# Relocating the vector engine's scratch for the SSM output-map products during the attention head loop

A Trainium2 kernel in raw Bass, reviewed for correctness before it was run.

## The reference

~~~python
import math
import jax, jax.numpy as jnp
from jax import lax
import numpy as np
D_MODEL = 1024
BATCH = 1
SEQ = 256
DEPTH = 2
HEAD_DIM = 64
D_MIX = D_MODEL
SSM_WIDTH = D_MIX // 4
SSM_CH = 16
SSM_GROUPS = SSM_WIDTH // SSM_CH
SSM_STATE = 64
ATTN_HEADS = (D_MIX - SSM_WIDTH) // (2 * HEAD_DIM)
MLA_HEADS = ATTN_HEADS
MLA_NOPE = HEAD_DIM
MLA_ROPE = HEAD_DIM // 2
MLA_V = HEAD_DIM
MLA_Q_RANK = 192
MLA_KV_RANK = 128
NSA_HEADS = ATTN_HEADS
NSA_KV_HEADS = 2
NSA_REP = NSA_HEADS // NSA_KV_HEADS
NSA_DIM = HEAD_DIM
CMP_BLOCK = 32
CMP_STRIDE = 16
SEL_BLOCK = 64
SEL_TOPN = 8
WINDOW = 256
REL_BUCKETS = 32
REL_MAX_DIST = 128
XATTN_HEADS = 4
XATTN_DIM = D_MODEL // XATTN_HEADS
MEM_TOKENS = 256
FF_DENSE = 2816
N_EXPERTS = 8
TOP_K = 2
FF_EXPERT = 3584
Q_BLOCK = 128
ROPE_THETA = 10000.0
EPS = 1e-6
NEG_INF = -1e30
FORCE = 1e9
N_DENSE = (DEPTH + 1) // 2
N_MOE = DEPTH // 2
MLA_WIDTH = MLA_HEADS * MLA_V
NSA_WIDTH = NSA_HEADS * NSA_DIM
IN_SPLITS = (SSM_WIDTH, MLA_Q_RANK, MLA_KV_RANK, MLA_ROPE, NSA_HEADS * NSA_DIM,
             6 * NSA_KV_HEADS * NSA_DIM, 3 * NSA_HEADS)
IN_COLS = sum(IN_SPLITS)
kernel_name = "hymba_s5_mla_nsa_moe_trunk"
def rmsnorm(x, g):
    xf = x.astype(jnp.float32)
    y = xf * lax.rsqrt(jnp.mean(xf * xf, axis=-1, keepdims=True) + EPS)
    return (y * g.astype(jnp.float32)).astype(x.dtype)
def softmax32(s):
    return jax.nn.softmax(s.astype(jnp.float32), axis=-1)
def t5_bucket(dist):
    n = jnp.maximum(dist, 0)
    exact = REL_BUCKETS // 2
    nf = jnp.maximum(n, exact).astype(jnp.float32)
    large = exact + (jnp.log(nf / exact) / math.log(REL_MAX_DIST / exact)
                     * (REL_BUCKETS - exact)).astype(jnp.int32)
    return jnp.where(n < exact, n, jnp.minimum(large, REL_BUCKETS - 1))
def rope_tables(seq, dim):
    pos = jnp.arange(seq, dtype=jnp.float32)
    inv = 1.0 / (ROPE_THETA ** (jnp.arange(0, dim, 2, dtype=jnp.float32) / dim))
    ang = pos[:, None] * inv[None, :]
    return jnp.cos(ang), jnp.sin(ang)
def apply_rope(x, cos, sin):
    half = x.shape[-1] // 2
    xf = x.astype(jnp.float32)
    x1, x2 = xf[..., :half], xf[..., half:]
    return jnp.concatenate([x1 * cos - x2 * sin, x2 * cos + x1 * sin], axis=-1).astype(x.dtype)
def _cplx_combine(e1, e2):
    a1r, a1i, b1r, b1i = e1
    a2r, a2i, b2r, b2i = e2
    ar = a2r * a1r - a2i * a1i
    ai = a2r * a1i + a2i * a1r
    br = a2r * b1r - a2i * b1i + b2r
    bi = a2r * b1i + a2i * b1r + b2i
    return (ar, ai, br, bi)
def ssm_mixer(u, a_re, a_im, b_re, b_im, c_re, c_im, d, log_dt, w_glu):
    f32 = jnp.float32
    bsz, seq, _ = u.shape
    ug = u.astype(f32).reshape(bsz, seq, SSM_GROUPS, SSM_CH)
    dt = jnp.exp(log_dt.astype(f32))[:, None]
    lr, li = a_re.astype(f32), a_im.astype(f32)
    mag = jnp.exp(lr * dt)
    ab_r, ab_i = mag * jnp.cos(li * dt), mag * jnp.sin(li * dt)
    den = lr * lr + li * li
    nr = ab_r - 1.0
    f_r = (nr * lr + ab_i * li) / den
    f_i = (ab_i * lr - nr * li) / den
    br, bi = b_re.astype(f32), b_im.astype(f32)
    bb_r = f_r[..., None] * br - f_i[..., None] * bi
    bb_i = f_r[..., None] * bi + f_i[..., None] * br
    bu_r = jnp.einsum('bsgc,gpc->bsgp', ug, bb_r)
    bu_i = jnp.einsum('bsgc,gpc->bsgp', ug, bb_i)
    a_r = jnp.broadcast_to(ab_r, bu_r.shape)
    a_i = jnp.broadcast_to(ab_i, bu_r.shape)
    _, _, h_r, h_i = lax.associative_scan(_cplx_combine, (a_r, a_i, bu_r, bu_i), axis=1)
    y = (jnp.einsum('bsgp,gcp->bsgc', h_r, c_re.astype(f32))
         - jnp.einsum('bsgp,gcp->bsgc', h_i, c_im.astype(f32))
         + d.astype(f32).reshape(SSM_GROUPS, SSM_CH) * ug)
    y = jax.nn.gelu(y.reshape(bsz, seq, SSM_WIDTH)).astype(u.dtype)
    return y * jax.nn.sigmoid(y @ w_glu)
def mla_mixer(cq, ckv, kr, q_norm, w_uq, kv_norm, w_ukv, cos, sin):
    bsz, seq, _ = cq.shape
    q = (rmsnorm(cq, q_norm) @ w_uq).reshape(bsz, seq, MLA_HEADS, MLA_NOPE + MLA_ROPE)
    q_nope = q[..., :MLA_NOPE]
    q_rope = apply_rope(q[..., MLA_NOPE:], cos[:, None, :], sin[:, None, :])
    kv = (rmsnorm(ckv, kv_norm) @ w_ukv).reshape(bsz, seq, MLA_HEADS, MLA_NOPE + MLA_V)
    k_nope, v = kv[..., :MLA_NOPE], kv[..., MLA_NOPE:]
    k_rope = apply_rope(kr, cos, sin)
    scale = (MLA_NOPE + MLA_ROPE) ** -0.5
    kpos = jnp.arange(seq)
    def block(i):
        qs = i * Q_BLOCK
        qn = lax.dynamic_slice_in_dim(q_nope, qs, Q_BLOCK, axis=1)
        qr = lax.dynamic_slice_in_dim(q_rope, qs, Q_BLOCK, axis=1)
        s = (jnp.einsum('bqhd,bkhd->bhqk', qn, k_nope)
             + jnp.einsum('bqhr,bkr->bhqk', qr, k_rope)).astype(jnp.float32) * scale
        t = qs + jnp.arange(Q_BLOCK)
        s = jnp.where(kpos[None, :] <= t[:, None], s, NEG_INF)
        p = softmax32(s).astype(v.dtype)
        return jnp.einsum('bhqk,bkhd->bqhd', p, v)
    o = lax.map(block, jnp.arange(seq // Q_BLOCK))
    return o.transpose(1, 0, 2, 3, 4).reshape(bsz, seq, MLA_WIDTH)
def nsa_compress(k, pe, w1, w2):
    bsz, seq, g, dh = k.shape
    ratio = CMP_BLOCK // CMP_STRIDE
    n_chunk = seq // CMP_STRIDE
    nbc = n_chunk - ratio + 1
    ch = k.reshape(bsz, n_chunk, CMP_STRIDE, g, dh)
    blocks = jnp.concatenate([ch[:, j:j + nbc] for j in range(ratio)], axis=2)
    blocks = blocks + pe[None, None, :, None, :]
    flat = blocks.transpose(0, 1, 3, 2, 4).reshape(bsz, nbc, g, CMP_BLOCK * dh)
    return jax.nn.gelu(flat @ w1) @ w2
def nsa_mixer(q, kv, gate_logits, cmp_pe, cmp_w1, cmp_w2, rel_bias):
    f32 = jnp.float32
    bsz, seq, _ = q.shape
    G, R, dh = NSA_KV_HEADS, NSA_REP, NSA_DIM
    dt = q.dtype
    q = q.reshape(bsz, seq, G, R, dh)
    kv = kv.reshape(bsz, seq, 6, G, dh)
    k_cr, v_cr, k_sl, v_sl, k_wn, v_wn = [kv[:, :, j] for j in range(6)]
    gates = jax.nn.sigmoid(gate_logits.astype(f32)).reshape(bsz, seq, 3, G, R).astype(dt)
    k_c = nsa_compress(k_cr, cmp_pe[0], cmp_w1[0], cmp_w2[0])
    v_c = nsa_compress(v_cr, cmp_pe[1], cmp_w1[1], cmp_w2[1])
    nbc = k_c.shape[1]
    nbs = seq // SEL_BLOCK
    n_sel = min(SEL_TOPN, nbs)
    c_end = jnp.arange(nbc) * CMP_STRIDE + CMP_BLOCK - 1
    ci = jnp.arange(nbc)[:, None]
    sj = jnp.arange(nbs)[None, :]
    overlap = ((ci * CMP_STRIDE <= sj * SEL_BLOCK + SEL_BLOCK - 1)
               & (ci * CMP_STRIDE + CMP_BLOCK - 1 >= sj * SEL_BLOCK)).astype(f32)
    k_sb = k_sl.reshape(bsz, nbs, SEL_BLOCK, G, dh).transpose(0, 3, 1, 2, 4)
    v_sb = v_sl.reshape(bsz, nbs, SEL_BLOCK, G, dh).transpose(0, 3, 1, 2, 4)
    pad = ((0, 0), (WINDOW, 0), (0, 0), (0, 0))
    k_wp = jnp.pad(k_wn, pad)
    v_wp = jnp.pad(v_wn, pad)
    rb_h = rel_bias.astype(f32)
    rb_grn = rb_h.reshape(REL_BUCKETS, G, R).transpose(1, 2, 0)
    b_ix = jnp.arange(bsz)[:, None, None, None]
    g_ix = jnp.arange(G)[None, :, None, None]
    gi5 = jnp.arange(G)[None, :, None, None, None]
    ri5 = jnp.arange(R)[None, None, :, None, None]
    scale = dh ** -0.5
    span = Q_BLOCK + WINDOW
    def head_bias(dist):
        return rb_h[t5_bucket(dist)].reshape(*dist.shape, G, R).transpose(2, 3, 0, 1)
    def block(i):
        qs = i * Q_BLOCK
        t = qs + jnp.arange(Q_BLOCK)
        qb = lax.dynamic_slice_in_dim(q, qs, Q_BLOCK, axis=1)
        gb = lax.dynamic_slice_in_dim(gates, qs, Q_BLOCK, axis=1)
        dist_c = t[:, None] - c_end[None, :]
        ok_c = dist_c >= 0
        s_c = jnp.einsum('bqgrd,bngd->bgrqn', qb, k_c).astype(f32) * scale + head_bias(dist_c)
        p_c = softmax32(jnp.where(ok_c, s_c, NEG_INF)) * ok_c.any(-1)[:, None].astype(f32)
        o_c = jnp.einsum('bgrqn,bngd->bqgrd', p_c.astype(dt), v_c)
        imp = jnp.einsum('bgrqn,nm->bgqm', p_c, overlap)
        cur = t // SEL_BLOCK
        forced = (sj == 0) | (sj == cur[:, None]) | (sj == cur[:, None] - 1)
        future = sj * SEL_BLOCK > t[:, None]
        imp = jnp.where(forced, FORCE, jnp.where(future, -FORCE, imp))
        _, idx = lax.top_k(imp, n_sel)
        k_g = k_sb[b_ix, g_ix, idx].reshape(bsz, G, Q_BLOCK, n_sel * SEL_BLOCK, dh)
        v_g = v_sb[b_ix, g_ix, idx].reshape(bsz, G, Q_BLOCK, n_sel * SEL_BLOCK, dh)
        kpos = (idx[..., None] * SEL_BLOCK + jnp.arange(SEL_BLOCK)).reshape(bsz, G, Q_BLOCK, n_sel * SEL_BLOCK)
        dist_s = t[:, None] - kpos
        bias_s = rb_grn[gi5, ri5, t5_bucket(dist_s)[:, :, None]]
        s_s = jnp.einsum('bqgrd,bgqmd->bgrqm', qb, k_g).astype(f32) * scale + bias_s
        p_s = softmax32(jnp.where((dist_s >= 0)[:, :, None], s_s, NEG_INF))
        o_s = jnp.einsum('bgrqm,bgqmd->bqgrd', p_s.astype(dt), v_g)
        k_w = lax.dynamic_slice_in_dim(k_wp, qs, span, axis=1)
        v_w = lax.dynamic_slice_in_dim(v_wp, qs, span, axis=1)
        kpos_w = qs - WINDOW + jnp.arange(span)
        dist_w = t[:, None] - kpos_w[None, :]
        ok_w = (dist_w >= 0) & (dist_w < WINDOW) & (kpos_w >= 0)[None, :]
        s_w = jnp.einsum('bqgrd,blgd->bgrql', qb, k_w).astype(f32) * scale + head_bias(dist_w)
        p_w = softmax32(jnp.where(ok_w, s_w, NEG_INF))
        o_w = jnp.einsum('bgrql,blgd->bqgrd', p_w.astype(dt), v_w)
        o = (gb[:, :, 0][..., None] * o_c + gb[:, :, 1][..., None] * o_s
             + gb[:, :, 2][..., None] * o_w)
        return o.reshape(bsz, Q_BLOCK, G * R * dh)
    o = lax.map(block, jnp.arange(seq // Q_BLOCK))
    return o.transpose(1, 0, 2, 3).reshape(bsz, seq, NSA_WIDTH)
def cross_attn(h, mem, g_x, g_mem, wq, wkv, wo):
    bsz, seq, _ = h.shape
    m = mem.shape[1]
    q = (rmsnorm(h, g_x) @ wq).reshape(bsz, seq, XATTN_HEADS, XATTN_DIM)
    kv = (rmsnorm(mem, g_mem) @ wkv).reshape(bsz, m, 2, XATTN_HEADS, XATTN_DIM)
    k, v = kv[:, :, 0], kv[:, :, 1]
    s = jnp.einsum('bshd,bmhd->bhsm', q, k).astype(jnp.float32) * XATTN_DIM ** -0.5
    p = softmax32(s).astype(v.dtype)
    o = jnp.einsum('bhsm,bmhd->bshd', p, v).reshape(bsz, seq, XATTN_HEADS * XATTN_DIM)
    return o @ wo
def swiglu(x, wg, wu, wd):
    return (jax.nn.silu(x @ wg) * (x @ wu)) @ wd
def moe_swiglu(x, router, wg, wu, wd):
    bsz, seq, d = x.shape
    xt = x.reshape(-1, d)
    logits = (xt @ router).astype(jnp.float32)
    top_v, top_i = lax.top_k(logits, TOP_K)
    w = jax.nn.softmax(top_v, axis=-1)
    comb = jnp.sum(jax.nn.one_hot(top_i, N_EXPERTS, dtype=jnp.float32) * w[..., None], axis=1)
    comb = comb.astype(xt.dtype)
    out = jnp.zeros_like(xt)
    for e in range(N_EXPERTS):
        out = out + comb[:, e:e + 1] * swiglu(xt, wg[e], wu[e], wd[e])
    return out.reshape(bsz, seq, d)
def setup_inputs(seed: int = 0) -> dict:
    key = jax.random.key(seed)
    ks = iter(jax.random.split(key, 48))
    f32 = jnp.float32
    L, G, P, C = DEPTH, SSM_GROUPS, SSM_STATE, SSM_CH
    def nrm(shape, scale):
        return jax.random.normal(next(ks), shape, f32) * scale
    def gain(shape):
        return 1.0 + nrm(shape, 0.02)
    return {
        "x": nrm((BATCH, SEQ, D_MODEL), 1.0),
        "mem": nrm((BATCH, MEM_TOKENS, D_MODEL), 1.0),
        "w_in": nrm((L, D_MODEL, IN_COLS), D_MODEL ** -0.5),
        "w_out": nrm((L, D_MIX, D_MODEL), D_MIX ** -0.5),
        "mix_norm": gain((L, D_MODEL)),
        "out_norm": gain((L, D_MIX)),
        "ssm_a_re": -0.5 + nrm((L, G, P), 0.01),
        "ssm_a_im": jnp.pi * jnp.arange(P, dtype=f32) + nrm((L, G, P), 0.01),
        "ssm_b_re": nrm((L, G, P, C), C ** -0.5),
        "ssm_b_im": nrm((L, G, P, C), C ** -0.5),
        "ssm_c_re": nrm((L, G, C, P), P ** -0.5),
        "ssm_c_im": nrm((L, G, C, P), P ** -0.5),
        "ssm_d": nrm((L, SSM_WIDTH), 1.0),
        "ssm_log_dt": jax.random.uniform(next(ks), (L, G), f32, math.log(1e-3), math.log(1e-1)),
        "ssm_w_glu": nrm((L, SSM_WIDTH, SSM_WIDTH), SSM_WIDTH ** -0.5),
        "mla_q_norm": gain((L, MLA_Q_RANK)),
        "mla_w_uq": nrm((L, MLA_Q_RANK, MLA_HEADS * (MLA_NOPE + MLA_ROPE)), MLA_Q_RANK ** -0.5),
        "mla_kv_norm": gain((L, MLA_KV_RANK)),
        "mla_w_ukv": nrm((L, MLA_KV_RANK, MLA_HEADS * (MLA_NOPE + MLA_V)), MLA_KV_RANK ** -0.5),
        "nsa_cmp_pe": nrm((L, 2, CMP_BLOCK, NSA_DIM), 0.1),
        "nsa_cmp_w1": nrm((L, 2, CMP_BLOCK * NSA_DIM, NSA_DIM), (CMP_BLOCK * NSA_DIM) ** -0.5),
        "nsa_cmp_w2": nrm((L, 2, NSA_DIM, NSA_DIM), NSA_DIM ** -0.5),
        "rel_bias": nrm((REL_BUCKETS, NSA_HEADS), 0.5),
        "xattn_norm": gain((L, D_MODEL)),
        "mem_norm": gain((L, D_MODEL)),
        "xattn_wq": nrm((L, D_MODEL, XATTN_HEADS * XATTN_DIM), D_MODEL ** -0.5),
        "xattn_wkv": nrm((L, D_MODEL, 2 * XATTN_HEADS * XATTN_DIM), D_MODEL ** -0.5),
        "xattn_wo": nrm((L, XATTN_HEADS * XATTN_DIM, D_MODEL), D_MODEL ** -0.5),
        "ffn_norm": gain((L, D_MODEL)),
        "dense_w_gate": nrm((N_DENSE, D_MODEL, FF_DENSE), D_MODEL ** -0.5),
        "dense_w_up": nrm((N_DENSE, D_MODEL, FF_DENSE), D_MODEL ** -0.5),
        "dense_w_down": nrm((N_DENSE, FF_DENSE, D_MODEL), FF_DENSE ** -0.5),
        "moe_router": nrm((N_MOE, D_MODEL, N_EXPERTS), D_MODEL ** -0.5),
        "moe_w_gate": nrm((N_MOE, N_EXPERTS, D_MODEL, FF_EXPERT), D_MODEL ** -0.5),
        "moe_w_up": nrm((N_MOE, N_EXPERTS, D_MODEL, FF_EXPERT), D_MODEL ** -0.5),
        "moe_w_down": nrm((N_MOE, N_EXPERTS, FF_EXPERT, D_MODEL), FF_EXPERT ** -0.5),
        "final_norm": gain((D_MODEL,)),
    }
def reference(x, mem, w_in, w_out, mix_norm, out_norm, ssm_a_re, ssm_a_im, ssm_b_re, ssm_b_im,
              ssm_c_re, ssm_c_im, ssm_d, ssm_log_dt, ssm_w_glu, mla_q_norm, mla_w_uq, mla_kv_norm,
              mla_w_ukv, nsa_cmp_pe, nsa_cmp_w1, nsa_cmp_w2, rel_bias, xattn_norm, mem_norm, xattn_wq,
              xattn_wkv, xattn_wo, ffn_norm, dense_w_gate, dense_w_up, dense_w_down, moe_router,
              moe_w_gate, moe_w_up, moe_w_down, final_norm):
    seq = x.shape[1]
    cos, sin = rope_tables(seq, MLA_ROPE)
    offsets = np.cumsum(IN_SPLITS)[:-1].tolist()
    o1 = SSM_WIDTH
    o2 = SSM_WIDTH + MLA_WIDTH
    h = x
    for l in range(DEPTH):
        proj = rmsnorm(h, mix_norm[l]) @ w_in[l]
        u, cq, ckv, kr, nq, nkv, ngate = jnp.split(proj, offsets, axis=-1)
        y_ssm = ssm_mixer(u, ssm_a_re[l], ssm_a_im[l], ssm_b_re[l], ssm_b_im[l], ssm_c_re[l],
                          ssm_c_im[l], ssm_d[l], ssm_log_dt[l], ssm_w_glu[l])
        y_mla = mla_mixer(cq, ckv, kr, mla_q_norm[l], mla_w_uq[l], mla_kv_norm[l], mla_w_ukv[l], cos, sin)
        y_nsa = nsa_mixer(nq, nkv, ngate, nsa_cmp_pe[l], nsa_cmp_w1[l], nsa_cmp_w2[l], rel_bias)
        g = out_norm[l]
        y = jnp.concatenate([rmsnorm(y_ssm, g[:o1]), rmsnorm(y_mla, g[o1:o2]),
                             rmsnorm(y_nsa, g[o2:])], axis=-1)
        h = h + y @ w_out[l]
        h = h + cross_attn(h, mem, xattn_norm[l], mem_norm[l], xattn_wq[l], xattn_wkv[l], xattn_wo[l])
        hn = rmsnorm(h, ffn_norm[l])
        if l % 2 == 0:
            h = h + swiglu(hn, dense_w_gate[l // 2], dense_w_up[l // 2], dense_w_down[l // 2])
        else:
            h = h + moe_swiglu(hn, moe_router[l // 2], moe_w_gate[l // 2], moe_w_up[l // 2],
                               moe_w_down[l // 2])
    return rmsnorm(h, final_norm)
_drawn_inputs = setup_inputs
def setup_inputs(seed=0):
    import zlib
    import numpy as np
    out = dict(_drawn_inputs(seed))
    spreads = {}
    factors = {'ssm_a_re': 23.238,
     'mla_q_norm': 3.098,
     'xattn_norm': 8.0,
     'mem_norm': 8.0,
     'final_norm': 7.202,
     'ffn_norm': 3.914}
    for name, (base, spread) in spreads.items():
        noise = np.random.default_rng([zlib.crc32(name.encode()), seed]).standard_normal(out[name].shape)
        drawn = base * np.exp(spread * noise) if base else spread * noise
        out[name] = __import__('jax').numpy.asarray(drawn.astype(out[name].dtype))
    for name, factor in factors.items():
        out[name] = (out[name] * factor).astype(out[name].dtype)
    return out
~~~

## The kernel before

This version failed with a data race:

~~~text
RaceCondition: Single-core race (core 0)
WRITE(pt) without proper synchronization with prior op WRITE(pt) which is DVE instruction #134, but this WRITE is only synchronized with DVE instructions through #126.
Prior Instruction I-9598 : DVE TensorTensor out=[dt.float32@pt_set:[[1024, 128], [1, 256]]] in=[dt.float32@lp_set+6949:[[7205, 128], [1, 256]], dt.float32@small_set+360:[[512, 128], [1, 8], [0, 32]]] op=AluOpType.mult 
Current Instruction I-7050 : ACT Activation wait:S[mm_done_0]>=32 out=[dt.float32@pt_set:[[1024, 128], [1, 384]]] in=[dt.float32@bank4_set:[[512, 128], [1, 384]], 0, 1, 0] func=ActivationFunctionType.Copy  update:S[act_drained_0]++1
~~~

Parts that the change does not touch are left out, as marked.

~~~python
import math
from contextlib import ExitStack
import concourse.bass as bass
from concourse import mybir
import numpy as np
ALU = mybir.AluOpType
ACT = mybir.ActivationFunctionType
AX = mybir.AxisListType
F32 = mybir.dt.float32
F32R = mybir.dt.float32r
U32 = mybir.dt.uint32
I32 = mybir.dt.int32
P = 128
D = 1024
KD = D // P
T = 256
TT = T // P
L = 2
NH = 6
HD = 64
NOPE, ROPE = 64, 32
QK = NOPE + ROPE
NCMP = 15
CSTRIDE = 16
NPAIR = 16
XH = 4
FD, FE = 2816, 3584
NE = 8
PIECE = 256
DENSE_PIECES, MOE_PIECES = FD // PIECE, FE // PIECE
EPS = 1e-6
NEG = -1e30
BUCKETS, MAX_DIST = 32, 128
RING = 6
SLOT = 2048
COMMON = 27
DENSE_CHUNKS = 3 * DENSE_PIECES
MOE_CHUNKS = 3 * MOE_PIECES
LAYER_CHUNKS = COMMON + DENSE_CHUNKS
assert LAYER_CHUNKS % RING == 0 and MOE_CHUNKS % RING == 0
CHUNKS = LAYER_CHUNKS + COMMON + NE * MOE_CHUNKS
MOE_FIRST = LAYER_CHUNKS + COMMON
LP = {}
# ... lines 44 to 48 left out
LPW = _at
C_MIX, C_OUT, C_XN, C_MEM, C_FFN = 0, 8, 16, 24, 32
C_ARE, C_AIM, C_LDT, C_D, C_KVN, C_QN, C_PE = 40, 48, 56, 64, 66, 67, 69
assert C_PE + 2 * NPAIR == LP["cols"][1]
CS = {}
# ... lines 54 to 58 left out
CSW = _at
ROT = 5
JOBS = []
COLUMN_BANKS = {"hT0": 5, "hT1": 6, "hT2": 7, "hT3": 4}
# ... lines 63 to 76 left out
HEADS = 18
LEAD = 3
MEM_FIRST, MEM_VALUES = 7, 11
MEMK = {2: 0, 6: 1, 10: 2, 14: 3}
STATES = {1: 3, 3: 4, 5: 5, 7: 6, 9: 7}
STATES_OUT = {1: (0, 1), 4: (2, 3), 8: (4, 5), 13: (6, 7)}
PAIR_ORDER = (0, 3, 1, 4, 2, 5)
# ... lines 84 to 131 left out
NAMES = [j[0] for j in JOBS]
assert len(set(NAMES)) == len(NAMES)
DRAINS = {e: [j[0] for j in JOBS if j[1] == e] for e in ("act", "dve")}
PLAIN = [j[0] for j in JOBS if j[2] is None]
INDEX_STEPS = 18
SUM_ORDER = (2, 0, 3, 1)
MOE_COUNTS = {"onehot": 2, "gathered": NE, "xe": NE, "oh_t": 1, "oh": 1, "silu": NE * MOE_PIECES, "hid": NE * MOE_PIECES,
# ... lines 139 to 149 left out
def trunk(nc, x, firsts, mem, weights, lparams, consts, onehot, relb, fgain, out, scratch, biasline, routed, expert_out, mem_cols):
    with ExitStack() as ctx:
        place = {}
        def sb(name, shape, dt=F32):
            place[name] = (nc.sbuf_base + 31) // 32 * 32
            return ctx.enter_context(nc.sbuf_tensor(name, shape, dt))
        def over(name, shape, of, at=0):
            return nc.alloc_sbuf_tensor_at(name, shape, F32R, offset=place[of] + 4 * at)
        def sem(name):
            return ctx.enter_context(nc.semaphore(name))
# ... lines 160 to 180 left out
        kc = attn[:, 3 * NH * T:4 * NH * T].rearrange("p (a b n) -> p a b n", a=2, b=3)
        pt = sb("pt", [P, 2, 512])
        xk = sb("xk", [P, KD, T])
        xv = sb("xv", [P, TT, D])
# ... lines 185 to 203 left out
        htu = over("htu", [P, 2, 512], "big", 1024)
        htl = over("htl", [P, 2, 512], "pt")
        colr = over("colr", [P, KD, T], "col")
        bigr = over("bigr", [P, KD, T], "big")
# ... lines 208 to 248 left out
        HALF = SLOT // 2
# ... lines 250 to 257 left out
        tmpd = w1f[:, 0:1024].rearrange("p (a n) -> p a n", a=4)
        tmpdf = w1f[:, 0:1024]
        tmpp = w1f[:, 1024:2048].rearrange("p (a n) -> p a n", a=4)
        kcf = kc[:, :, :, :].rearrange("p a b n -> p (a b n)")
# ... lines 262 to 285 left out
        banks = [ctx.enter_context(nc.psum_tensor(f"bank{i}", [P, 512], F32)) for i in range(8)]
# ... lines 287 to 546 left out
        N = MOE_PIECES
# ... lines 548 to 1083 left out
        def _(pe):
# ... lines 1085 to 1174 left out
            for l in range(L):
                xh = columns[l]
                if l == 0:
# ... lines 1178 to 1180 left out
                    pe.wait_ge(p_dve, 1)
                    mm(banks[3][0:NH, 0:384], pt[0:33, 1, 0:NH], pt[0:33, 0, 0:384], start=True, stop=True).then_inc(p_pe, 1)
                    for _ in range(6):
                        pe.transpose(banks[5][:, 0:P], ident, ident)
# ... lines 1185 to 1196 left out
                for t in range(TT):
                    ins = mm(banks[5][:, t * P:(t + 1) * P], ones, pt[:, 0, t * P:(t + 1) * P], start=True, stop=True)
                ins.then_inc(rows_spread[l], 1)
                narrow_tokens_out("zB", 2, xh, coll)
# ... lines 1201 to 1336 left out
                def outputs(i):
# ... lines 1338 to 1343 left out
                    else:
                        a = (i // NH - 1) * 128 + gi * 64
                        v = [vs[:, t, a:a + 64] for t in range(TT)]
                    p = pt[:, i % 2, :]
                    mm(ob[0][:, hh * 64:(hh + 1) * 64], p[:, 0:128], v[0], start=True, stop=True)
                    mm(ob[1][:, hh * 64:(hh + 1) * 64], p[:, 128:256], v[0], start=True, stop=False)
# ... lines 1350 to 1442 left out
                for i in range(XH):
# ... lines 1444 to 1447 left out
                    for m in range(2):
                        for kt in range(2):
                            a = i * 256 + m * P
                            ins = mm(bank(f"xo{i}")[:, m * T:(m + 1) * T], xv[:, kt, a:a + P], pt[:, i % 2, kt * T:(kt + 1) * T],
                                     start=(kt == 0), stop=(kt == 1))
                    finish(f"xo{i}", ins)
# ... lines 1454 to 1482 left out
        def _(act):
            A = act.activation
# ... lines 1485 to 1524 left out
            act.dma_start(lp[:, 0:LP["cols"][1]], lparams[0][:, 0:LP["cols"][1]]).then_inc(cols_landed, 16)
            act.dma_start(pt[0:33, 0, :], onehot).then_inc(bias_landed, 16)
            act.dma_start(pt[0:33, 1, 0:NH], relb).then_inc(bias_landed, 16)
            act.wait_ge(cols_landed, 16)
            step_lengths(0)
# ... lines 1530 to 1533 left out
            for l in range(L):
# ... lines 1535 to 1580 left out
                for t in range(TT):
                    A(pt[:, 0, t * 192:(t + 1) * 192], z[:, t, 0:192], ACT.Square, accum_out=ss[:, 2 + t:3 + t])
                for t in range(TT):
                    ins = A(pt[:, 1, t * 128:(t + 1) * 128], z[:, t, 192:320], ACT.Square, accum_out=ss[:, 4 + t:5 + t])
                ins.then_inc(ss_ready[l], 1)
                layer_chunk_upper(act, l, 5)
# ... lines 1587 to 1654 left out
                for i in range(HEADS):
# ... lines 1656 to 1665 left out
                    if i >= 2:
                        act.wait_ge(pe_note[l], i - 1)
                    drained(A(pt[:, i % 2, 0:384], bank(f"pT{i}")[:, 0:384], ACT.Copy))
                    if i + LEAD < HEADS and i not in MEMK:
                        exponentials(i + LEAD)
# ... lines 1671 to 1674 left out
                wait_tile(act, l, "gl")
                drained(A(pt[:, 0, :], bank("gl")[:, :], ACT.Tanh, scale=0.5))
                layer_chunk_upper(act, l, MEM_VALUES + 2)
                memory_values(0, 0)
# ... lines 1679 to 1721 left out
                def last_features():
                    transposes_upper(l, "f", C_FFN, (2, 3), colu)
                def next_steps():
                    act.wait_ge(next_lp_landed, 16)
                    step_lengths(1)
                def rows_and_weights():
                    act.wait_ge(rstd_ready[l], 5)
                    for t in range(TT):
                        A(row[:, t, :], h[:, t, :], ACT.Copy, scale=rstd[:, t:t + 1]).then_inc(row_ready[l], 1)
                    act.wait_ge(route, 2)
                    A(wd[:, 0:2], wd[:, 0:2], ACT.Exp).then_inc(route, 1)
                if l == 0:
                    dense_act(act, first_features, last_features, next_steps, lambda: (magnitudes(1), trigonometry(1)))
                    layer_chunk_upper(act, 1, 0)
                    layer_chunk_upper(act, 1, 1)
                else:
                    moe_act(act, moe[0], weights_used, RING + MOE_FIRST, landed, MOE_FIRST, rows_and_weights)
            def finish(m):
                last_rows_act(act, m, weights_used, RING + (MOE_FIRST if m is moe[0] else CHUNKS))
                for n, q in enumerate(SUM_ORDER):
                    hs = h[:, q // 2, (q % 2) * 512:(q % 2 + 1) * 512]
                    act.wait_ge(m["added"], m.at("added", n + 1))
                    A(bigf[:, q * 512:(q + 1) * 512], hs, ACT.Square, accum_out=ssh[:, q:q + 1]).then_inc(f_act, 1)
                act.wait_ge(f_weighted, 1)
                act.wait_ge(f_pool, 1)
                A(row[:, 1, :], row[:, 1, :], ACT.Copy, scale=rstd[:, 1:2]).then_inc(scaled_second, 1)
                act.wait_ge(scaled_second, 1)
                act.dma_start(out_rows[:, 1, :], row[:, 1, :]).then_inc(s_out, 16)
            act.wait_ge(flag_ready, 1)
            v = act.value_load(flag[0:1, 0:1], min_val=0, max_val=1)
            with act.If(v == 0):
                finish(moe[0])
            with act.Else():
                last_rows_act(act, moe[0], weights_used, RING + MOE_FIRST)
                act.wait_ge(flag_again, 1)
                moe_act(act, moe[1], weights_used, RING + CHUNKS, landed, CHUNKS, lambda: None)
                finish(moe[1])
        @block.vector
        def _(dve):
            seq = [0]
            def link(ins):
                seq[0] += 1
                ins.then_inc(dve_seq, 1)
                dve.wait_ge(dve_seq, seq[0])
            def drained(ins):
                ins.then_inc(dve_drained[l], 1)
            def settled(name):
                dve.wait_ge(dve_drained[l], DRAINS["dve"].index(name) + 1)
            def tt(out, a, b, op):
                return dve.tensor_tensor(out, a, b, op)
            def squares(src, junk, to):
                return dve.tensor_tensor_reduce(junk, src, src, 1.0, 0.0, ALU.mult, ALU.add, to)
            def mean_eps(a, n, width):
                return dve.tensor_scalar(ss[:, a:a + n], ss[:, a:a + n], 1.0 / width, EPS, ALU.mult, ALU.add)
            def transposes_lower(stage, to, gain, n, tiles=range(4), up=colr):
                for i in tiles:
                    dve.wait_ge(tr_upper[l], n + i + 1)
                    for k in range(2):
                        kk = 2 * i + k
                        ins = dve.scalar_tensor_tensor(to[:, kk, :], bank(f"{stage}T{i}")[:, k * T:(k + 1) * T],
                                                       cols[:, gain + kk:gain + kk + 1], f32(up[:, kk, :]),
                                                       ALU.mult, ALU.subtract)
                    drained(ins)
            for ap, v in ((ql[64:128, 1, :], 0.0), (hid[:, :], 0.0), (kcT[:, :, :], 0.0), (pc[:, :, :, :], 0.0),
                          (xc[:, :, :, :], NEG)):
                dve.memset(ap, v)
            q = [par[:, i, :] for i in range(16)]
            dt_, x1, th, kk, red, ab, mag, sn, cn, abr, abi, den, nr, fr, fi, tmp = q
            lr, li = cols[:, C_ARE:C_ARE + 8], cols[:, C_AIM:C_AIM + 8]
            def angles(l):
                dve.wait_ge(trig_ready[l], 1)
                tt(x1, lr, dt_, ALU.mult).then_inc(par_ready[l], 1)
                link(tt(th, li, dt_, ALU.mult))
                magic = 12582912.0
                link(dve.tensor_scalar(kk, th, 1.0 / (2 * math.pi), magic, ALU.mult, ALU.add))
                link(dve.tensor_scalar(kk, kk, -magic, None, ALU.add))
                c1 = 6.28125
                c2 = float(np.float32(np.round((2 * math.pi - c1) * 2 ** 20) / 2 ** 20))
                c3 = 2 * math.pi - c1 - c2
                link(dve.scalar_tensor_tensor(red, kk, -c1, th, ALU.mult, ALU.add))
                link(dve.scalar_tensor_tensor(red, kk, -c2, red, ALU.mult, ALU.add))
                link(dve.scalar_tensor_tensor(red, kk, -c3, red, ALU.mult, ALU.add))
                link(dve.tensor_scalar(red, red, 3.1415925, -3.1415925, ALU.min, ALU.max))
                link(dve.tensor_scalar(ab, red, -1.0, None, ALU.mult))
                link(tt(ab, ab, red, ALU.min))
                dve.tensor_scalar(ab, ab, 1.0, math.pi / 2, ALU.mult, ALU.add).then_inc(par_ready[l], 1)
            def input_factors(l):
                tt(den, lr, lr, ALU.mult)
                link(tt(tmp, li, li, ALU.mult))
                link(tt(den, den, tmp, ALU.add))
                link(dve.reciprocal(den, den))
                dve.wait_ge(trig_ready[l], 4)
                tt(abr, mag, cn, ALU.mult)
                link(tt(abi, mag, sn, ALU.mult))
                link(dve.tensor_scalar(nr, abr, -1.0, None, ALU.add))
                tt(fr, nr, lr, ALU.mult)
                link(tt(tmp, abi, li, ALU.mult))
                link(tt(fr, fr, tmp, ALU.add))
                link(tt(fr, fr, den, ALU.mult))
                tt(fi, abi, lr, ALU.mult)
                link(tt(tmp, nr, li, ALU.mult))
                link(tt(fi, fi, tmp, ALU.subtract))
                link(tt(fi, fi, den, ALU.mult))
            def x_lower(half):
                for k in range(4 * half, 4 * half + 4):
                    if k % 2 == 0:
                        dve.wait_ge(tr_upper[0], k // 2 + 1)
                    ins = dve.scalar_tensor_tensor(coll[:, k, :], opening_x[half][:, k % 4, :], cols[:, C_MIX + k:C_MIX + k + 1],
                                                   f32(colr[:, k, :]), ALU.mult, ALU.subtract)
                    if k % 2:
                        ins.then_inc(dve_drained[0], 1)
            def first_chunk_lower(half):
                dve.wait_ge(wt_upper[0] if half else first_upper, 1)
                xw = slice(half * HALF, (half + 1) * HALF)
                dve.tensor_tensor(lower[:, 0, xw], opening_w[half], f32(coluf[:, xw]),
                                  ALU.subtract).then_inc(wt_split[0] if half else first_split, 1)
            angles(0)
            for l in range(L):
                xh = columns[l]
                if l:
                    transposes_lower("h", coll, C_MIX, 0, up=xh)
                else:
                    x_lower(0)
                    dve.wait_ge(bias_landed, 32)
                    dve.tensor_scalar(pt[0:33, 1, 0:NH], pt[0:33, 1, 0:NH], 8.0, None, ALU.mult).then_inc(p_dve, 1)
                    first_chunk_lower(0)
                    x_lower(1)
                    first_chunk_lower(1)
                    dve.wait_ge(p_pe, 1)
                    dve.tensor_copy(biasrow, banks[3][0:NH, 0:384]).then_inc(p_dve, 1)
                layer_chunk_lower(dve, l, 1)
                dve.wait_ge(squared[l], 1)
                mean_eps(0, 2, D).then_inc(ss_ready[l], 1)
                input_factors(l)
                dve.wait_ge(rstd_ready[l], 1)
                dve.tensor_scalar(rstd_half, rstd[:, 0:2], 0.5, None, ALU.mult)
                if l == 0:
                    dve.wait_ge(cst_landed, 16)
                for t in range(TT):
                    ins = dve.tensor_scalar(pt[:, 0, t * P:(t + 1) * P], ident, rstd[:, t:t + 1], None, ALU.mult)
                ins.then_inc(diagonal_ready[l], 1)
                layer_chunk_lower(dve, l, 2)
                dve.wait_ge(rows_spread[l], 1)
                spread = dve.tensor_copy(rows_bc[:, :], banks[5][:, 0:T])
                if l == 0:
                    spread.then_inc(rows_read, 1)
                    dve.wait_ge(rows_read, 1)
                else:
                    link(spread)
                wait_tile(dve, l, "u")
                if l == 0:
                    tt(uT[:, 0, :], banks[0][:, 0:T], rows_bc[:, :], ALU.mult)
                    drained(tt(uT[:, 1, :], banks[7][:, 0:T], rows_bc[:, :], ALU.mult))
                else:
                    drained(tt(uT[:, :, :], bank("u")[:, :].rearrange("p (c n) -> p c n", c=2),
                               rows_bc[:, :].unsqueeze(1).broadcast_to([P, 2, T]), ALU.mult))
                layer_chunk_lower(dve, l, 3)
                dve.memset(krp[:, :, 0:64], 0.0)
                link(dve.memset(kc[:, :, 2, :], 0.0))
                dve.tensor_copy(kc[:, :, 2, 0:32:2], cols[:, C_PE:C_PE + 32].rearrange("p (v m) -> p v m", v=2))
                layer_chunk_lower(dve, l, 4)
                wait_drained(dve, l, "zB")
                link(dve.tensor_scalar(gates, gates, 1.0, 0.5, ALU.add, ALU.mult))
                def rotate(out, x1, x2, c, s):
                    if len(x1.shape) == 3:
                        a, b = (rt[:, i, 0:TT * 16].rearrange("p (t n) -> p t n", t=TT) for i in range(2))
                    else:
                        a, b = (rt[:, i, :].rearrange("p (t h n) -> p t h n", t=TT, h=NH) for i in range(2))
                    tt(a, x1, c, ALU.mult)
                    link(tt(b, x2, s, ALU.mult))
                    link(tt(out[0], a, b, ALU.subtract))
                    tt(a, x2, c, ALU.mult)
                    link(tt(b, x1, s, ALU.mult))
                    return tt(out[1], a, b, ALU.add)
                rotate((krp[:, :, 64:80], krp[:, :, 80:96]), z[:, :, 320:336], z[:, :, 336:352], cos2, sin2).then_inc(rope_ready[l], 1)
                layer_chunk_lower(dve, l, 5)
                wait_tile(dve, l, "q0")
                b = bank("q0")[:, :].rearrange("p (m n) -> p m n", m=2)
                r = rows_bc[:, :].unsqueeze(1).broadcast_to([P, 2, T])
                drained(tt(qz[:, 0:2, :], b, r, ALU.mult))
                layer_chunk_lower(dve, l, 6)
                wait_tile(dve, l, "q1")
                tt(qz[:, 2, :], bank("q1")[:, 0:256], rows_bc[:, :], ALU.mult)
                drained(tt(kslT[:, :], bank("q1")[:, 256:512], rows_bc[:, :], ALU.mult))
                for v, name in enumerate(("ck", "cv")):
                    wait_tile(dve, l, name)
                    for gi in range(2):
                        x = slice(gi * 64, (gi + 1) * 64)
                        b = bank(name)[x, 0:T]
                        tt(kc[0:64, v, gi, :], b, rows_bc[x, :], ALU.mult)
                        ins = tt(kc[64:128, v, gi, 0:255], b[:, 1:256], rows_bc[x, 1:256], ALU.mult)
                    drained(ins)
                dve.wait_ge(lp_landed, 16)
                def output_maps():
                    frb, fib = (f.unsqueeze(2).broadcast_to([P, 8, 32]) for f in (fr, fi))
                    t0 = pt[:, 0, 0:256].rearrange("p (j n) -> p j n", j=8)
                    t1 = pt[:, 1, 0:256].rearrange("p (j n) -> p j n", j=8)
                    tt(cp[:, 0], ct[:, 0], frb, ALU.mult)
                    tt(t0, ct[:, 1], fib, ALU.mult)
                    tt(cp[:, 1], ct[:, 0], fib, ALU.mult)
                    link(tt(t1, ct[:, 1], frb, ALU.mult))
                    tt(cp[:, 0], cp[:, 0], t0, ALU.subtract)
                    dve.scalar_tensor_tensor(cp[:, 1], cp[:, 1], -1.0, t1, ALU.mult, ALU.subtract).then_inc(ct_ready[l], 1)
                def states(j):
                    wait_tile(dve, l, f"bu{j}")
                    if j == 0:
                        dve.wait_ge(ftab_ready[l], l + 1)
                    b = bank(f"bu{j}")[:, :].rearrange("p (c n) -> p c n", c=2)
                    f0, f1 = (ftab[l][c][:, j, :].unsqueeze(1).broadcast_to([P, 2, T]) for c in range(2))
                    if j >= 4:
                        dve.wait_ge(g_free[l], j - 3)
                    gg = state[j % 4]
                    tt(tmpd[:, 0:2, :], b, f0, ALU.mult)
                    drained(tt(tmpd[:, 2:4, :], b, f1, ALU.mult))
                    settled(f"bu{j}")
                    tt(gg[:, 0, :], tmpd[:, 0, :], tmpd[:, 3, :], ALU.add)
                    link(tt(gg[:, 1, :], tmpd[:, 1, :], tmpd[:, 2, :], ALU.subtract))
                    for c in range(2):
                        ins = dve.tensor_tensor_scan(gg[:, c, :], mag[:, j:j + 1].broadcast_to([P, T]), gg[:, c, :], 0.0,
                                                     ALU.mult, ALU.add)
                    ins.then_inc(scan_ready[l], 1)
                def memory_lower():
                    dve.wait_ge(mem_back if l else mem_kept, 16)
                    for k in range(KD):
                        dve.wait_ge(mem_upper[l], k + 1)
                        dve.scalar_tensor_tensor(memr[:, k, :], memraw[:, k, :], cols[:, C_MEM + k:C_MEM + k + 1],
                                                 f32(xh[:, k, :]), ALU.mult, ALU.subtract).then_inc(mem_split[l], 1)
                wait_tile(dve, l, "hid")
                b = bank("hid")
                link(dve.tensor_copy(rt[:, 0, 0:1], b[:, 30:31]))
                drained(dve.tensor_scalar(hid[:, :].rearrange("p (g n) -> p g n", g=2)[:, :, 0:NCMP],
                                          b[:, 0:30].rearrange("p (g n) -> p g n", g=2), rt[:, 0, 0:1], None, ALU.add))
                settled("hid")
                wait_tile(dve, l, "qr")
                b = bank("qr")[:, 0:384].rearrange("p (t h n) -> p t h n", t=TT, h=NH)
                c, s = (x.unsqueeze(2).broadcast_to([P, TT, NH, 16]) for x in (cos2, sin2))
                drained(rotate((qrow[:, :, :, 64:80], qrow[:, :, :, 80:96]), b[:, :, :, 0:16], b[:, :, :, 16:32], c, s))
                states(0)
                states(1)
                wait_tile(dve, l, "kcv")
                b = bank("kcv")
                dve.tensor_copy(kcT[0:64, 0, :], b[0:64, 0:16])
                dve.tensor_copy(kcT[64:128, 1, :], b[64:128, 0:16])
                drained(tt(vbd[:, :].rearrange("p (h n) -> p h n", h=NH), b[0:96, 16:80].unsqueeze(1).broadcast_to([96, NH, 64]),
                           cs("vcm")[0:96, :].unsqueeze(2).broadcast_to([96, NH, 64]), ALU.mult))
                states(2)
                def masked_scores(i):
                    wait_tile(dve, l, f"s{i}")
                    if i >= 4:
                        wait_tile(dve, l, f"pT{i - 4}")
                    b, p = bank(f"s{i}"), prob[:, i % 4, :]
                    a = 2 * head_of(i)
                    m = cmask if i < NH else btab[:, head_of(i) % NH, :]
                    sc = -float(QK) ** -0.5 if i < NH else -float(HD) ** -0.5
                    dve.tensor_tensor_reduce(p[:, 0:128], b[:, 0:128], m[:, 128:256], sc, 3.0e38, ALU.add, ALU.min,
                                             mx[:, a:a + 1])
                    drained(dve.tensor_tensor_reduce(p[:, 128:384], b[:, 128:384], m, sc, 3.0e38, ALU.add, ALU.min,
                                                     mx[:, a + 1:a + 2]))
                dve.wait_ge(bias_back, 16)
                wait_tile(dve, l, "sc")
                b = bank("sc")[:, 0:192].rearrange("p (t h n) -> p t h n", t=2, h=NH)
                tt(xc[:, 0, :, 0:7], b[:, 0, :, 0:7], btab[:, :, 159:256:CSTRIDE], ALU.add)
                ins = tt(xc[:, 1, :, 0:NCMP], b[:, 1, :, 0:NCMP], btab[:, :, 31:256:CSTRIDE], ALU.add)
                drained(ins)
                settled("sc")
                cmx3 = cmx.rearrange("p (t h) -> p t h", t=2)
                csum3 = csum.rearrange("p (t h) -> p t h", t=2)
                link(dve.tensor_reduce(cmx3, xc[:, :, :, 0:NCMP], AX.X, ALU.max))
                tt(pc[:, :, :, 0:NCMP], xc[:, :, :, 0:NCMP], cmx3.unsqueeze(3).broadcast_to([P, TT, NH, NCMP]),
                   ALU.subtract).then_inc(cmp_ready[l], 1)
                masked_scores(0)
                dve.wait_ge(cexp_ready[l], 1)
                link(dve.tensor_reduce(csum3, pc[:, :, :, 0:NCMP], AX.X, ALU.add))
                link(dve.reciprocal(csum, csum))
                link(tt(csum3, csum3, gates[:, :, 0:NH], ALU.mult))
                link(tt(csum3, csum3, cs("okc").unsqueeze(2).broadcast_to([P, TT, NH]), ALU.mult))
                masked_scores(1)
                masked_scores(2)
                wait_tile(dve, l, "qT2")
                for t in range(TT):
                    wait_tile(dve, l, f"oc{t}")
                    drained(tt(row[:, t, 640:1024].rearrange("p (h n) -> p h n", h=NH),
                               bank(f"oc{t}")[:, 0:384].rearrange("p (h n) -> p h n", h=NH),
                               csum3[:, t, :].unsqueeze(2).broadcast_to([P, NH, 64]), ALU.mult))
                def group_outputs(n):
                    dve.wait_ge(prob_ready[l], NH * (n + 1))
                    s3 = sums[:, 12 * n:12 * n + 12].rearrange("p (h t) -> p t h", t=2)
                    r3 = rinv[:, 12 * n:12 * n + 12].rearrange("p (t h) -> p t h", t=2)
                    link(dve.reciprocal(r3, s3))
                    if n:
                        link(tt(r3, r3, gates[:, :, n * NH:(n + 1) * NH], ALU.mult))
                    dve.wait_ge(pe_note[l], NH * (n + 1))
                    for t in range(TT):
                        o = ob[t][:, 0:384].rearrange("p (h n) -> p h n", h=NH)
                        w = r3[:, t, :].unsqueeze(2).broadcast_to([P, NH, 64])
                        a = (256, 640, 640)[n]
                        to = row[:, t, a:a + 384]
                        if n == 0:
                            tt(to.rearrange("p (h n) -> p h n", h=NH), o, w, ALU.mult).then_inc(o_read[l], 1)
                        else:
                            x = tmpdf[:, t * 512:t * 512 + 384]
                            tt(x.rearrange("p (h n) -> p h n", h=NH), o, w, ALU.mult).then_inc(o_read[l], 1)
                            dve.wait_ge(o_read[l], TT * n + t + 1)
                            link(tt(to, to, x, ALU.add))
                for i in range(HEADS):
                    for n in scored_at(i):
                        masked_scores(n)
                    if i == 0:
                        output_maps()
                        memory_lower()
                        layer_chunk_lower(dve, l, MEM_FIRST)
                    if i in MEMK:
                        layer_chunk_lower(dve, l, MEM_FIRST + MEMK[i] + 1)
                    if i in STATES:
                        states(STATES[i])
                    if i == HEADS - LEAD - 1:
                        dve.wait_ge(g_free[l], 8)
                        for c in range(2):
                            dve.scalar_tensor_tensor(uT[:, c, :], uT[:, c, :], cols[:, C_D + c:C_D + c + 1], yb[:, c * T:(c + 1) * T],
                                                     ALU.mult, ALU.add).then_inc(ys_pre[l], 1)
                    if i in (NH, 2 * NH):
                        group_outputs(i // NH - 1)
                layer_chunk_lower(dve, l, MEM_VALUES + 1)
                group_outputs(2)
                wait_tile(dve, l, "yr")
                wait_drained(dve, l, "gl")
                y3 = row[:, :, 0:256]
                drained(dve.scalar_tensor_tensor(y3, pt[:, 0, :].rearrange("p (t n) -> p t n", t=2), 1.0, bank("yr")[:, :].rearrange("p (t n) -> p t n", t=2),
                                                 ALU.add, ALU.mult))
                settled("yr")
                link(dve.tensor_scalar(y3, y3, 0.5, None, ALU.mult))
                for s, (a, n) in enumerate(((0, 256), (256, 384), (640, 384))):
                    for t in range(TT):
                        ins = squares(row[:, t, a:a + n], w1f[:, t * D + a:t * D + a + n], ss[:, 2 * s + t:2 * s + t + 1])
                link(ins)
                mean_eps(0, 2, 256)
                mean_eps(2, 4, 384).then_inc(ss_ready[l], 1)
                layer_chunk_lower(dve, l, MEM_VALUES + 2)
                dve.wait_ge(rstd_ready[l], 3)
                for s, (a, n) in enumerate(((0, 256), (256, 384), (640, 384))):
                    ins = dve.tensor_scalar(row[:, 1, a:a + n], row[:, 1, a:a + n], rstd[:, 2 * s + 1:2 * s + 2], None, ALU.mult)
                ins.then_inc(row_ready[l], 1)
                layer_chunk_lower(dve, l, MEM_VALUES + 3)
                layer_chunk_lower(dve, l, 15)
                def add_half(stage, n, t):
                    wait_tile(dve, l, f"{stage}{n}_{t}")
                    hs = h[:, t, n * 512:(n + 1) * 512]
                    drained(tt(hs, hs, bank(f"{stage}{n}_{t}")[:, :], ALU.add))
                def half_squares(stage, n, t):
                    settled(f"{stage}{n}_{t}")
                    hs = h[:, t, n * 512:(n + 1) * 512]
                    return squares(hs, w1f[:, t * D + n * 512:t * D + (n + 1) * 512], ssh[:, 2 * n + t:2 * n + t + 1])
                def row_mean():
                    link(tt(ss[:, 0:2], ssh[:, 0:2], ssh[:, 2:4], ALU.add))
                    mean_eps(0, 2, D).then_inc(ss_ready[l], 1)
                transposes_lower("y", xor, C_OUT, 4, (0, 1))
                layer_chunk_lower(dve, l, 16)
                transposes_lower("y", xor, C_OUT, 4, (2, 3))
                layer_chunk_lower(dve, l, 17)
                for t in range(TT):
                    add_half("wo", 0, t)
                for t in range(TT):
                    half_squares("wo", 0, t)
                layer_chunk_lower(dve, l, 18)
                transposes_lower("x", xor, C_XN, 8, (0, 1))
                add_half("wo", 1, 0)
                layer_chunk_lower(dve, l, 19)
                add_half("wo", 1, 1)
                half_squares("wo", 1, 0)
                transposes_lower("x", xor, C_XN, 8, (2, 3))
                link(half_squares("wo", 1, 1))
                row_mean()
                layer_chunk_lower(dve, l, 20)
                dve.wait_ge(rstd_ready[l], 4)
                link(dve.tensor_scalar(xsc, rstd[:, 0:2], 0.0625, None, ALU.mult))
                layer_chunk_lower(dve, l, 21)
                def memory_max(i):
                    wait_tile(dve, l, f"xs{i}")
                    link(dve.tensor_reduce(xmx[:, 2 * i:2 * i + 2], bank(f"xs{i}")[:, :].rearrange("p (t n) -> p t n", t=2),
                                           AX.X, ALU.max))
                    dve.scalar_tensor_tensor(xnm[:, 2 * i:2 * i + 2], xmx[:, 2 * i:2 * i + 2], -1.0, xsc,
                                             ALU.mult, ALU.mult).then_inc(xmax_ready[l], 1)
                def over_sums(i):
                    wait_drained(dve, l, f"xs{i}")
                    link(dve.reciprocal(xri[:, 2 * i:2 * i + 2], xsum[:, 2 * i:2 * i + 2]))
                    for t in range(TT):
                        p = xprob[:, i % 3, t * T:(t + 1) * T]
                        ins = dve.tensor_scalar(p, p, xri[:, 2 * i + t:2 * i + t + 1], None, ALU.mult)
                    ins.then_inc(xprob_ready[l], 1)
                def probabilities_drain(i):
                    wait_tile(dve, l, f"xp{i}")
                    if i >= 2:
                        wait_tile(dve, l, f"xo{i - 2}")
                    drained(dve.tensor_copy(pt[:, i % 2, :], bank(f"xp{i}")[:, :]))
                memory_max(0)
                layer_chunk_lower(dve, l, 22)
# ... lines 2118 to 2440 left out
def kernel(**inputs):
# ... lines 2442 to 2458 left out
    t = {k: nc.dram_tensor(f"in_{k}", v.shape, F32, kind="ExternalInput").ap() for k, v in arrays.items()}
    out = nc.dram_tensor("out_0", (T, D), F32, kind="ExternalOutput").ap()
    scratch = nc.dram_tensor("skewed_bias", (NH, P, 384), F32, kind="Internal").ap()
    biasline = nc.dram_tensor("bias_rows", (NH, 384), F32, kind="Internal").ap()
    routed = nc.dram_tensor("routed_rows", ((NE + 4) * P, D), F32, kind="Internal").ap()
    mem_cols = nc.dram_tensor("memory_columns", (P, KD * T), F32, kind="Internal").ap()
    expert_out = nc.dram_tensor("expert_rows", ((NE - 1) * P + 1, D), F32, kind="Internal").ap()
# ... lines 2466 to 2469 left out
~~~

## The change

`output_maps()` folds the complex input factors `fr`, `fi` into the SSM output matrices `ct`, giving the maps `cp` that the tensor engine later multiplies with the scanned states. Its two intermediate products lived in `pt`, which the scalar engine fills with transposed probabilities during the head loop. They move to the first 512 columns of `tmpdf`, the vector engine's own scratch from the state computation. The transposed-probability drains then share no memory with this work, and no wait is added to the loop.

~~~diff
--- before.py
+++ after.py
@@ -1913,10 +1913,10 @@
                     drained(ins)
                 dve.wait_ge(lp_landed, 16)
                 def output_maps():
                     frb, fib = (f.unsqueeze(2).broadcast_to([P, 8, 32]) for f in (fr, fi))
-                    t0 = pt[:, 0, 0:256].rearrange("p (j n) -> p j n", j=8)
-                    t1 = pt[:, 1, 0:256].rearrange("p (j n) -> p j n", j=8)
+                    t0 = tmpdf[:, 0:256].rearrange("p (j n) -> p j n", j=8)
+                    t1 = tmpdf[:, 256:512].rearrange("p (j n) -> p j n", j=8)
                     tt(cp[:, 0], ct[:, 0], frb, ALU.mult)
                     tt(t0, ct[:, 1], fib, ALU.mult)
                     tt(cp[:, 1], ct[:, 0], fib, ALU.mult)
                     link(tt(t1, ct[:, 1], frb, ALU.mult))
~~~

## The check

The check is the build for the chip, then a run in the instruction-level simulator with its race detector on. The run must end, and the outputs must be finite and agree with the reference within bounds. The ways it can end:

A. it passes
B. a data race: two accesses to the same memory (SBUF, PSUM or DRAM) that nothing orders, a PSUM bank conflict among them
C. a semaphore race: a wait that different increments can meet, or an increment or clear that is not ordered with a wait and can change what the wait sees
D. deadlock or hang: instructions wait on each other for ever, whether the build finds the cycle, the simulator stops, or the run times out
E. NaN or inf turns up in an output or on the way
F. wrong values: finite, but they differ from the reference by more than the check allows
G. a read of memory that was never written or still holds another tile's data, or an access out of bounds
H. the build refuses the kernel: no space, an operand or instruction that the hardware rules do not allow, or a check of the builder such as low-precision accumulation
I. the chip stops the program with an error

## The review, before the run

**The reported race.** `t0` wrote `pt[:, 0, 0:256]` while the scalar engine's `drained(A(pt[:, i % 2, 0:384], ...))` wrote the same columns for head 0. After the edit `output_maps()` touches only `ct`, `fr`, `fi`, `cp` and `tmpdf`, so that collision is gone. The same holds for `t1` against head 1.

**Size and layout.** `tmpdf` is `w1f[:, 0:1024]`. `t0` takes columns 0–255 and `t1` takes 256–511. Each is viewed as 8×32, matching `ct[:, c]` and `frb`/`fib`. All operands are fp32 and the arithmetic is unchanged. Safe.

**Earlier owners of these columns.**
- The compression weights appear to have lived here. `wait_tile(dve, l, "hid")` precedes every `states` call, and `states(0)` to `states(2)` already overwrite the columns. Safe.
- `states(2)` reads all of `tmpd`. Its second read is `link(tt(gg[:, 1, :], tmpd[:, 1, :], tmpd[:, 2, :], ...))`, and the engine waits there, which covers the first read too. The new writes are ordered after them. Safe.
- The Pool scratch `tmpp` is columns 1024–2047 and is disjoint. Safe.

**Inside `output_maps`.** `link` on the `t1` product covers the earlier `cp[:, 0]`, `t0` and `cp[:, 1]`. Both final operations therefore read finished data. Safe.

**The next owner, which deserves the least trust.** The last two instructions read the scratch: `tt(cp[:, 0], cp[:, 0], t0, ALU.subtract)` and then the `scalar_tensor_tensor` that reads `t1`. Neither is linked. The second only increments `ct_ready[l]`, and the vector engine does not wait on that semaphore in the code shown.

At `i == 1`, `STATES[1] = 3` runs `states(3)`. Its first write is `tt(tmpd[:, 0:2, :], b, f0, ALU.mult)`, columns 0–511, exactly `t0` and `t1`. This is a write after a read with no direct wait.

An indirect order would have to come from the waits in between:
- `memory_lower` waits on `mem_kept`/`mem_back` and `mem_upper`.
- `layer_chunk_lower` presumably waits for an upper half.
- `masked_scores` waits on `s{n}` and, for later heads, `pT{n-4}`.
- `states(3)` waits on `bu3`. The `g_free` wait starts only at `j >= 4`.

The memory and weight halves precede the `MEMK` work, which starts at 2. The scores and `bu3` need banks whose previous drains most likely lie before `output_maps`. The failure report fits this: at the head-0 drain the scalar engine knew the vector engine only through #126, while `t0` was #134. The one clear candidate is the tensor engine's `ct_ready` wait for `STATES_OUT[1] = (0, 1)`. It helps only if it stands before `bu3` or an `i == 1` score in that engine's stream, and that code is not shown.

Does the detector care about such a pair on one engine? The code behaves as if it does. `rotate` links `out[0]` before rewriting `a`, although the vector engine never reads `out[0]`. `settled("hid")` serves only to finish the read of `rt[:, 0, 0:1]` before `rotate` rewrites `rt`. Every earlier use of `tmpd` likewise ends in a link. The new tenant is the first without one.

**Later uses.** `states(3)` to `states(7)` each end their `tmpd` reads with a link. `group_outputs(1)` and `group_outputs(2)` write `tmpdf` after those. Safe.

**Counts.** No increments or waits change, so deadlock and semaphore races are unlikely. In-order execution would keep the values right even if the pair is flagged. The previous run stopped early in the head loop, so later code was not exercised by it.

A 0.37, B 0.53, C 0.02, D 0.01, E 0.01, F 0.03, G 0.01, H 0.01, I 0.01

Forecast: B

## The result

The version failed with a data race.

~~~text
RaceCondition: Single-core race (core 0)
WRITE(lp) without proper synchronization with prior op READ(lp) which is DVE instruction #137, but this WRITE is only synchronized with DVE instructions through #136.
Prior Instruction I-9602 : DVE TensorTensor wait:S[dve_seq]>=38 out=[dt.float32@cp_set:[[512, 128], [1, 256]]] in=[dt.float32@cp_set:[[512, 128], [1, 256]], dt.float32@lp_set+2533:[[7205, 128], [1, 256]]] op=AluOpType.subtract 
Current Instruction I-9628 : DVE TensorTensor wait:S[mm_done_0]>=34 out=[dt.float32@lp_set+2533:[[7205, 128], [1, 512]]] in=[dt.float32@bank1_set:[[512, 128], [1, 512]], dt.float32@big_set+768:[[4096, 128], [0, 2], [1, 256]]] op=AluOpType.mult 
~~~

## The repair

A later version passed the same check. Against the failing version:

~~~diff
--- before.py
+++ after.py
@@ -2022,18 +2022,19 @@
                             x = tmpdf[:, t * 512:t * 512 + 384]
                             tt(x.rearrange("p (h n) -> p h n", h=NH), o, w, ALU.mult).then_inc(o_read[l], 1)
                             dve.wait_ge(o_read[l], TT * n + t + 1)
                             link(tt(to, to, x, ALU.add))
                 for i in range(HEADS):
                     for n in scored_at(i):
                         masked_scores(n)
                     if i == 0:
                         output_maps()
+                        dve.wait_ge(ct_ready[l], 1)
                         memory_lower()
                         layer_chunk_lower(dve, l, MEM_FIRST)
                     if i in MEMK:
                         layer_chunk_lower(dve, l, MEM_FIRST + MEMK[i] + 1)
                     if i in STATES:
                         states(STATES[i])
                     if i == HEADS - LEAD - 1:
                         dve.wait_ge(g_free[l], 8)
                         for c in range(2):
~~~

## Why

**What collides.** `output_maps()` ends with two instructions that read its scratch. They are `tt(cp[:, 0], cp[:, 0], t0, ALU.subtract)` and the `scalar_tensor_tensor` that reads `t1`. After the change, `t0` is `tmpdf[:, 0:256]` and `t1` is `tmpdf[:, 256:512]`. The next user of those columns is `states(3)`, whose first write is `tt(tmpd[:, 0:2, :], b, f0, ALU.mult)`. `tmpd` and `tmpdf` are two views of `w1f[:, 0:1024]`, so this write covers columns 0 to 511, the whole of `t0` and `t1`.

**Matching the message.**
- The earlier report called the `t0` product DVE instruction #134. Counting in `output_maps()`, the second `cp` product is #135, the `t1` product is #136, the subtraction is #137 and the last instruction is #138.
- The prior instruction in the new report is #137. It subtracts into `cp` and reads 256 columns at `lp_set+2533`, which is `t0`.
- It carries `wait:S[dve_seq]>=38`, the wait that `link(tt(t1, ct[:, 1], frb, ALU.mult))` adds. That wait orders everything through #136, which is the number at which the report stops.
- The current instruction writes 512 columns from the same `lp_set+2533`. It reads `big_set+768` with a zero-step dimension of two. 768 is 3 × 256, row `j = 3` of the table broadcast in `states`.
- `STATES` maps head 1 to `states(3)`, so this is trip `i == 1`. `mm_done_0` and `dve_seq` 38 place it in layer 0.

**Why nothing ordered the pair.** #137 is not linked. #138 increments `ct_ready[l]`, but the vector engine does not wait for it in the lines shown. `memory_lower` and `masked_scores` contain no `link` or `settled`; their waits are for other engines or a DMA. `states(3)` waits for `bu3`, seen as `mm_done_0>=34`. Its `g_free` wait starts at `j >= 4`. The report shows that none of the waits on this path, left-out helpers included, carried #137 back to the vector engine. In `pt` the scratch collided with the scalar engine's drain; in `tmpdf` it collides with the vector engine's own next use.

**The repair.** The one added line is `dve.wait_ge(ct_ready[l], 1)`, directly after `output_maps()`. `ct_ready[l]` is incremented on completion of #138, the last reader of the scratch. Just as the link on #136 covered #133 to #135, a wait on #138 covers #137. Every later vector instruction, `states(3)` included, is then ordered after both reads. The wait uses an existing increment, and the index `l` applies it in both layers.

This is a cure: it adds the missing order rather than hiding the access. The other lines of the repair diff are unchanged context. The later version passed with this line and the scratch still in `tmpdf`, so the move itself was sound once ordered. Wrapping the last instruction in `link` instead would need it to carry two increments; that variant is not run.

**What is not settled.** The tool names only the `t0` read. By the column arithmetic the `t1` read in #138 is exposed in the same way, but no message reports it. Layer 1 runs the same lines and was not reached by the failing run.

## On a chip

Harm on a chip is unlikely: the VectorE queue is strict FIFO by the Trainium skill ("TensorE: Matmul & The Clock Gate"), and #138 and the eight `memory_lower` instructions stand between the read and the overwriting write. The skill's page "VectorE: DVE Perf Modes" measures stale same-engine read-after-write with no semaphore, removed even by one intervening DVE op, but gives no measurement for a write after a read. So in this schedule mainly the checker objects, and nothing shown tests the pair on silicon.

## The review in hindsight

The review was right and named the exact pair. The deciding step was to follow the new scratch to its next owner: "At `i == 1`, `STATES[1] = 3` runs `states(3)`. Its first write is `tt(tmpd[:, 0:2, :], b, f0, ALU.mult)`, columns 0–511, exactly `t0` and `t1`." It added that the last two readers are unlinked and that the vector engine does not wait for `ct_ready[l]` in the code shown.

It then asked whether the checker objects to a pair on one engine. It answered from the code's own habits in `rotate`, in `settled("hid")` and in the linked ends of `states`. The report confirms that it does.

The remaining doubt was an indirect order through the tensor engine's wait for `ct_ready`, in code that is left out. The review marked this as open, and the message closes it: the write is ordered only through #136. No real flaw shows in the reasoning.

## What to carry to other kernels

When scratch moves to another buffer to escape a race, list the new buffer's previous and next users and find the wait that orders each, even when all of them run on one engine. The simulator's race detector here reported a same-engine write after a read that no semaphore ordered. An increment on the last reader orders nothing for its own engine until that engine waits on it, directly or through another engine. Instruction numbers in race reports can be counted against the source: the last ordered number points at the last instruction whose completion the accessing engine had waited for, directly or through another engine; here that was the linked `t1` product.
